# A change to a kernel

A Trainium2 kernel in Tile for eight cores. Each change is traced through the code before it is run; then its result is given, and at the end why.

## The inputs

From the reference program:

~~~python
D_MODEL = 1024
BATCH = 1
SEQ = 256
DEPTH = 2
D_MIX = D_MODEL
D_MLSTM = D_MIX // 2
D_S5 = D_MIX - D_MLSTM
MLSTM_HEADS = 4
MLSTM_HEAD_DIM = D_MLSTM // MLSTM_HEADS
MLSTM_CHUNK = 64
CONV_WIDTH = 4
S5_GROUP = 16
S5_GROUPS = D_S5 // S5_GROUP
S5_STATE = 64
D_FF_DENSE = 2816
N_EXPERTS = 8
TOP_K = 2
D_FF_EXPERT = 3584
N_DENSE = (DEPTH + 1) // 2
N_MOE = DEPTH // 2
RMS_EPS = 1e-6
PROJ_SPLITS = (D_MLSTM, 2 * D_MLSTM, 3 * D_MLSTM, 4 * D_MLSTM,
               4 * D_MLSTM + MLSTM_HEADS, 4 * D_MLSTM + 2 * MLSTM_HEADS)
PROJ_COLS = 4 * D_MLSTM + 2 * MLSTM_HEADS + D_S5
kernel_name = "hybrid_mlstm_s5_moe_trunk"
~~~

The reference program's inputs, by name, type and shape, before any split over the cores:

~~~text
x: bfloat16 [1, 256, 1024]
norm_mix: bfloat16 [2, 1024]
w_in: bfloat16 [2, 1024, 2568]
conv_qk: bfloat16 [2, 4, 1024]
b_igate: bfloat16 [2, 4]
b_fgate: bfloat16 [2, 4]
norm_mlstm: bfloat16 [2, 512]
s5_a_re: bfloat16 [2, 32, 64]
s5_a_im: bfloat16 [2, 32, 64]
s5_log_dt: bfloat16 [2, 32]
s5_b_re: bfloat16 [2, 32, 64, 16]
s5_b_im: bfloat16 [2, 32, 64, 16]
s5_c_re: bfloat16 [2, 32, 16, 64]
s5_c_im: bfloat16 [2, 32, 16, 64]
s5_d: bfloat16 [2, 512]
w_glu: bfloat16 [2, 512, 512]
norm_s5: bfloat16 [2, 512]
w_out: bfloat16 [2, 1024, 1024]
norm_ffn: bfloat16 [2, 1024]
ffn_w_gate: bfloat16 [1, 1024, 2816]
ffn_w_up: bfloat16 [1, 1024, 2816]
ffn_w_down: bfloat16 [1, 2816, 1024]
moe_w_router: bfloat16 [1, 1024, 8]
moe_b_router: bfloat16 [1, 8]
moe_w_gate: bfloat16 [1, 8, 1024, 3584]
moe_w_up: bfloat16 [1, 8, 1024, 3584]
moe_w_down: bfloat16 [1, 8, 3584, 1024]
norm_final: bfloat16 [1024]
~~~

## The kernel

This version passes the check below. Parts that the changes do not touch are left out, as marked.

~~~python
import math
from contextlib import ExitStack
import concourse.bass as bass
from concourse import mybir
F32 = mybir.dt.float32
F16 = mybir.dt.float16
BF16 = mybir.dt.bfloat16
F32R = mybir.dt.float32r
ALU = mybir.AluOpType
ACT = mybir.ActivationFunctionType
AX = mybir.AxisListType
ENG = mybir.EngineType
CORES = ("core_a", "core_b", "hbm")
GROUPS = [list(range(8))]
EPS = 1e-6
L = 4
NCH = 256 // L
NGU = 7
NDN = 5
LNEXP = "natural_log_exp_and_others"
SILU = "silu_and_others"
GELU = "gelu_apprx_tanh_and_others"
EXP = "exp_and_others"
SOFTPLUS = "softplus"
# ... lines 25 to 37 left out
def kernel(tc, ins, outs):
    nc = tc.nc
    V, S, G, T, SP = nc.vector, nc.scalar, nc.gpsimd, nc.tensor, nc.sync
# ... lines 41 to 44 left out
    with es:
        es.enter_context(tc.manual_schedule(engines={ENG.PE, ENG.Activation, ENG.DVE, ENG.SP, ENG.Pool}))
        const = es.enter_context(tc.sbuf_pool(name="const", bufs=1))
        gus = [const.tile([128, 8, 896], BF16, name=f"gus{i}") for i in range(NGU)]
        dns = [const.tile([128, 4, 1024], BF16, name=f"dns{i}") for i in range(NDN - 1)]
        wbig = const.tile([128, 4112], BF16, name="wbig")
# ... lines 51 to 56 left out
        def ps(shape, name, dt=F32):
            return pss.tile(shape, dt, name=name, tag="s")
        def ft(name, tag=None, shape=(128, 256), dt=F32):
            return act.tile(list(shape), dt, name=name, tag=tag or name)
        behind = [None]
        mk = const.tile([1, 4], F32, name="mk")
        def mark():
            behind[0] = G.memset(mk[:], 0.0).ins.name
        def load(eng, out, in_):
            d = eng.dma_start(out=out, in_=in_)
            if behind[0] is not None:
                tc.add_manual_dep(d.ins, behind[0], mybir.DependencyInfo(mybir.DependencyClass.Sync, mybir.DependencyReason.DATA),
                                  reason="bulk loads queue up after the send")
        xin = act.tile([128, 2, 1024], BF16, name="xin", tag="T4")
        for a in range(2):
            SP.dma_start(out=xin[:, a], in_=ins["x"][0, 128 * a:128 * a + 128, :])
        ldt = const.tile([128, 2, 2], BF16, name="ldt")
# ... lines 74 to 77 left out
        vr = const.tile([8, 128], BF16, name="vr")
        vrc = const.tile([16, 128], BF16, name="vrc")
        S.dma_start(out=vr[:], in_=ins["norm_mix"][0].rearrange("(k p) -> k p", p=128))
        cq = ins["conv_qk"][:, :, :].rearrange("l j c -> (l j) c")
        S.dma_start(out=vrc[0:8, :], in_=cq[:, bass.ds(head * 128, 128)])
        S.dma_start(out=vrc[8:16, :], in_=cq[:, bass.ds(head * 128 + 512, 128)])
        vr2 = const.tile([13, 128], BF16, name="vr2")
        NC_ = 514
        wraw, wglu, wout_raw, wif = [], [], [], []
        def load_mix(l, small=True):
            w = wbig[:].rearrange("p (k c) -> p k c", c=NC_)
            wi = ins["w_in"][l].rearrange("(k p) c -> p k c", p=128)
            def part(dst, n, off):
                load(SP, w[:, :, dst:dst + n], wi[:, :, bass.ds(off, n)])
            f8 = wp.tile([128, 8, 8], BF16, name=f"wif{l}", tag="wif")
# ... lines 93 to 101 left out
        def pick_gates(l):
            w, f8 = wraw[l], wif[l]
            for a in range(2):
                V.tensor_copy(w[:, :, 384 + a:385 + a], f8[:, :, bass.ds(head + 4 * a, 1)])
        def load_glu(l):
            g = wp.tile([128, 4, 512], BF16, name=f"wglu{l}", tag="wglu")
            load(SP, g[:], ins["w_glu"][l].rearrange("(k p) c -> p k c", p=128))
            wglu.append(g)
        def load_out(l):
            o = wp.tile([128, 8, 128], BF16, name=f"woutr{l}", tag="woutr")
            load(SP, o[:], ins["w_out"][l].rearrange("(k p) c -> p k c", p=128))
            wout_raw.append(o)
# ... lines 114 to 122 left out
        xown = act.tile([128, 2, 128], BF16, name="xown")
        SP.dma_start(out=xown[:], in_=ins["x"][0][:, bass.ds(pid * 128, 128)].rearrange("(a p) d -> p a d", p=128))
        Q = G
        a_raw = const.tile([128, 2, 2, 2], BF16, name="a_raw")
        b_raw = const.tile([128, 2, 2, 2, 16], BF16, name="b_raw")
        c_raw = const.tile([64, 2, 2, 64], BF16, name="c_raw")
        def load_b(l, eng):
            for ci, kb in enumerate(("s5_b_re", "s5_b_im")):
                eng.dma_start(out=b_raw[:, ci, l], in_=ins[kb][l].rearrange("(j g) p h -> (g p) j h", g=2))
        id32 = const.tile([128, 128], F32, name="id32")
        G.memset(id32[:], 1.0)
        G.affine_select(out=id32[:], in_=id32[:], compare_op=ALU.is_equal, fill=0.0, base=0, pattern=[[-1, 128]], channel_multiplier=1)
        for ci, ka in enumerate(("s5_a_re", "s5_a_im")):
            Q.dma_start(out=a_raw[:, ci], in_=ins[ka][:, :, :].rearrange("l (j g) p -> (g p) l j", g=2))
        mi = const.tile([128, L + NCH], F32, name="mi")
        G.iota(mi[:, 0:L], pattern=[[1, L]], base=1, channel_multiplier=0, allow_small_or_imprecise_dtypes=True)
        G.iota(mi[:, L:], pattern=[[L, NCH]], base=0, channel_multiplier=0, allow_small_or_imprecise_dtypes=True)
        bg = const.tile([128, 2, 2], BF16, name="bg")
# ... lines 141 to 152 left out
        brt = const.tile([128, 8], BF16, name="brt")
        wr_own = const.tile([128, 8], BF16, name="wr_own")
        nfin = const.tile([128, 128], BF16, name="nfin")
# ... lines 156 to 160 left out
        def load_gate(e):
            load(SP, gus[(e + 1) % NGU][:, :, 0:448], ins["moe_w_gate"][0, e].rearrange("(k p) c -> p k c", p=128))
        def load_up(e, k0=0, k1=8):
            wg = gus[(e + 1) % NGU]
            wu = ins["moe_w_up"][0, e].rearrange("(k p) c -> p k c", p=128)
            load(SP, wg[:, k0:k1, 448:896], wu[:, k0:k1])
        def load_gu(e):
            load_gate(e)
            load_up(e)
        def load_dn(e, part=None):
            wd = dns[(e + 1) % NDN]
            if 3 <= e < NDN and part != 1:
                G.memset(wd[0:64, 3], 0.0)
            wsrc = ins["moe_w_down"][0, e, 64:448].rearrange("(k p) c -> p k c", p=128)
            if part != 1:
                load(SP, wd[64:128, 3], ins["moe_w_down"][0, e, 0:64])
                load(SP, wd[:, 0:1], wsrc[:, 0:1])
            if part != 0:
                load(SP, wd[:, 1:3], wsrc[:, 1:3])
        idr = const.tile([128, 128], F32R, name="idr")
        V.tensor_copy(idr[:], id32[:])
        idb = const.tile([128, 128], BF16, name="idb")
        V.tensor_copy(idb[:], id32[:])
        id16 = const.tile([128, 128], F16, name="id16")
        V.tensor_copy(id16[:], id32[:])
        oneb = const.tile([128, 128], BF16, name="oneb")
        V.memset(oneb[:], 1.0)
        one16 = const.tile([128, 128], F16, name="one16")
        V.memset(one16[:], 1.0)
        one32 = const.tile([128, 64], F32, name="one32")
        V.memset(one32[:], 1.0)
        z16 = const.tile([128, 512], F16, name="z16")
        V.memset(z16[:], 0.0)
        mhalf = const.tile([128, 1], F32, name="mhalf")
        V.memset(mhalf[:], -0.5)
        epst = const.tile([128, 3], F32, name="epst")
# ... lines 197 to 199 left out
        mC = const.tile([64, 4], F32, name="mC")
        G.memset(mC[:], 1.0)
        G.affine_select(out=mC[:], in_=mC[:], compare_op=ALU.is_ge, fill=0.0, base=0, pattern=[[-16, 4]], channel_multiplier=1)
        G.affine_select(out=mC[:], in_=mC[:], compare_op=ALU.is_ge, fill=0.0, base=15, pattern=[[16, 4]], channel_multiplier=-1)
        mem = gus[NGU - 1][:].rearrange("p k c -> p (k c)").bitcast(F16)
        abd, LC = mem[:, 0:2208], mem[:, 2208:4416]
        ct = wp.tile([128, 2, 2, 128], F16, name="ct")
# ... lines 207 to 209 left out
        wt_ = [pswm.tile([128, 512], F32, name="pwarm")]
        def warm(n):
            for _ in range(n):
                T.matmul(wt_[0][:], lhsT=z16[:, 0:128], rhs=z16[:], start=True, stop=True)
        ssq0 = const.tile([128, 2], F32, name="ssq0")
        xsq0 = act.tile([128, 1024], BF16, name="xsq0", tag="T3")
# ... lines 216 to 224 left out
        vT = const.tile([128, 24], F32, name="vT")
        vT2 = const.tile([128, 13], F32, name="vT2")
# ... lines 227 to 230 left out
        def late_vectors():
            pv2 = ps([128, 13], "pv2", BF16)
            T.transpose(pv2[:], vr2[:], idb[0:13, 0:13])
            V.tensor_copy(vT2[:], pv2[:])
        warm(7)
        hx0 = act.tile([128, 8, 256], F16, name="hx0", tag="T2")
        def hx0_op(k):
            V.tensor_scalar(hx0[:, k], ptx[k // 4][:, k % 4], vT[:, k:k + 1], None, ALU.mult)
        def rstd(ssq, r=None, raw=False):
            if r is None:
                r = act.tile([128, 2], F32, name="rtok", tag="rtok")
            if raw:
                G.tensor_scalar(r[:], ssq, 1.0 / 1024, EPS, ALU.mult, ALU.add)
                ssq = r[:]
            G.tensor_tensor(r[:], ssq, mhalf[:, 0:1].to_broadcast([128, 2]), ALU.pow)
            return r
        def rbcast(r):
            rq = act.tile([128, 2], F32R, name="rq", tag="rq")
            V.tensor_copy(rq[:], r[:])
            prb = ps([128, 256], "prb")
            for a in range(2):
                T.matmul(prb[:, 128 * a:128 * a + 128], lhsT=rq[:, a:a + 1].to_broadcast([128, 128]), rhs=idr[:], start=True, stop=True)
            rb = ft("rb")
            S.activation(rb[:], prb[:], ACT.Copy)
            return rb
        NM = L + NCH
        MAGIC = 12582912.0
        sc = const.tile([128, 4, 2, NM], F32, name="sc", tag="sc")
        sc16 = const.tile([128, 4, 2, NCH], F16, name="sc16", tag="sc16")
        mag = const.tile([128, 4, L], F32, name="mag")
        pw = const.tile([128, 4, 2, L], F32, name="pw")
        pw16 = const.tile([128, 4, 2, L], F16, name="pw16")
        fk = const.tile([128, 4, 2, L], F32, name="fk")
        a32 = const.tile([128, 2, 2, 2], F32, name="a32")
        adt = const.tile([128, 2, 2, 2], F32, name="adt")
        dt = const.tile([128, 2, 2], F32, name="dt")
        ph = const.tile([128, 4], F32, name="ph")
        pr = const.tile([128, 4], F32, name="pr")
        taus = [None, None]
        def s5_phase(l, between):
            q = slice(2 * l, 2 * l + 2)
            tau = wp.tile([128, 2, 2, NM], F32, name=f"tau{l}", tag="tau")
            tr = wp.tile([128, 2, 2, NM], F32, name=f"tr{l}", tag="D")
            V.tensor_tensor(tau[:, :, 0], mi[:, None, :].to_broadcast([128, 2, NM]), ph[:, q, None].to_broadcast([128, 2, NM]), ALU.mult)
            between()
            V.tensor_scalar(tau[:, :, 1], tau[:, :, 0], 0.25, None, ALU.add)
            between()
            V.tensor_scalar(tr[:], tau[:], MAGIC, MAGIC, ALU.add, ALU.subtract)
            between()
            V.tensor_tensor(tau[:], tau[:], tr[:], ALU.subtract)
            taus[l] = tau
        def s5_sin(l):
            S.activation(sc[:, 2 * l:2 * l + 2], taus[l][:], ACT.Sin, scale=6.283185)
        def s5_zoh(E, l, mid=None):
# ... lines 285 to 287 left out
            zre = const.tile([128, 2], F32, name=f"zre{l}")
            E.tensor_scalar(zre[:], pw[:, q, 0, 0], -1.0, None, ALU.add)
            are, aim = a32[:, 0, l], a32[:, 1, l]
            tmp = const.tile([128, 6, 2], F32, name=f"tmpf{l}")
# ... lines 292 to 303 left out
            t1 = const.tile([128, 2, 2, L], F32, name=f"t1{l}")
# ... lines 305 to 311 left out
        rlam = const.tile([128, 2, 2], F32, name="rlam")
        def s5_copies(E, l):
            q = slice(2 * l, 2 * l + 2)
            E.tensor_copy(pw16[:, q], pw[:, q])
            E.tensor_copy(sc16[:, q], sc[:, q, :, L:])
        def bd(t, off, n):
            v = t[:, off:off + 2112].rearrange("p (j x) -> p j x", x=1056)[:, :, 0:1024]
            return v.rearrange("p j (c k m) -> p j c k m", c=2, k=L)[:, :, :, :, 0:n]
        at = lambda t, j, c, k: t[:, j * 1024 + c * 512 + k * 128:j * 1024 + c * 512 + k * 128 + 128]
        s5w = [None, None]
        def s5_a(E, l):
            m = [act.tile([128, 2, L, 16], F32, name=f"m{i}", tag=t) for i, t in enumerate(("P1", "P2", "Z", "tb"))]
# ... lines 324 to 335 left out
        def s5_bt(l):
            pt = []
            for j in range(2):
                p = ps([128, 2, L, 128], "ptr", F16)
                for c in range(2):
                    for k in range(L):
                        T.transpose(p[:, c, k], at(abd, j, c, k), id16[:])
                pt.append(p)
            return pt
        LB = mem[:, 4416:6464].rearrange("p (j c k m) -> p j c k m", j=2, c=2, k=L)
        def s5_be(pt):
            V.tensor_copy(LB[:, 0], pt[0][:])
            S.activation(LB[:, 1], pt[1][:], ACT.Copy)
        def s5_pad(E, l):
            cpad = act.tile([64, 2, 4, 64], BF16, name=f"cpad{l}")
            for c in range(2):
                E.tensor_tensor(cpad[:, c], c_raw[:, c, l, None, :].to_broadcast([64, 4, 64]), mC[:, :, None].to_broadcast([64, 4, 64]), ALU.mult)
            return cpad
        def s5_c(l, cpad):
            pc = ps([128, 2, 2, 64], "pct", BF16)
            for c in range(2):
                for j in range(2):
                    T.transpose(pc[:, c, j], cpad[:, c, 2 * j:2 * j + 2].rearrange("p a b -> p (a b)"), idb[0:64, 0:64])
            S.activation(ct[:, 0, :, 64:128], pc[:, 0], ACT.Copy)
            S.activation(ct[:, 1, :, 64:128], pc[:, 1], ACT.Copy, scale=-1.0)
        def s5_k(l):
            dsk = act.tile([128, 128], F16, name="dsk", tag="dsk")
# ... lines 363 to 365 left out
            for k in range(L):
# ... lines 367 to 371 left out
                if k == 0:
                    T.matmul(pk[:, k], lhsT=dsk[:], rhs=id16[:], start=False, stop=True)
            return pk
        def s5_d(l, pk):
            LK = mem[:, 6464:6976].rearrange("p (k m) -> p k m", k=L)
            S.activation(LK[:], pk[:], ACT.Copy)
            return LK
        ccs = [None, None]
        def s5_e(E, l, part):
            sh2 = [128, 2, L, 32]
            u = [act.tile(sh2, F16, name=f"us{i}", tag=f"us{i}{part}") for i in range(2)]
            if part == 0:
                ccs[l] = act.tile([128, 2, 2, 32], F16, name="cc", tag="cc")
# ... lines 385 to 392 left out
        def s5_td(E, l):
            TD = wp.tile([128, 2, 2, NCH], F32, name=f"TD{l}", tag="TD")
            for j in range(2):
                E.tensor_scalar(TD[:, :, j], one32[:, None, 0:NCH].to_broadcast([128, 2, NCH]), mag[:, 2 * l + j, L - 1:L], None, ALU.mult)
            E.memset(TD[:, :, :, 0:1], 0.0)
            return TD
        def fold_weights(l):
            wo = wp.tile([128, 4, 128], F16, name=f"wo{l}", tag="wo")
            V.scalar_tensor_tensor(wo[:], wout_raw[l][:, 4:8], 0.5, g_s5(l)[:, :, None].to_broadcast([128, 4, 128]), ALU.mult, ALU.mult)
            return wo
        def fold_conv(l, E):
            cd = wp.tile([128, 2, 4, 128], F16, name=f"cd{l}", tag="cd")
            for a in range(2):
                for j in range(4):
                    c = 8 + 8 * a + 4 * l + j
                    E.tensor_scalar(cd[:, a, j], id16[:], vT[:, c:c + 1], None, ALU.mult)
            return cd
        def allgather(dst, src):
            with tc.collective(replica_groups=GROUPS, shared_outs=[dst[:]], sems=1) as cc:
                (recv,) = cc.sems
                inc = cc.remote_dma_broadcast_einops(dst[:], src[:], remote_sem=recv, repeat="R p f -> S p R f")
                mark()
                cc.wait_inc(recv, inc, acquire=[dst[:]])
        def alltoall(dst, src):
            with tc.collective(replica_groups=GROUPS, shared_outs=[dst[:]], sems=1) as cc:
                (recv,) = cc.sems
                inc = cc.remote_dma_broadcast_einops(dst[:], src, remote_sem=recv, rearrange="R p S f -> S p R f")
                mark()
                cc.wait_inc(recv, inc, acquire=[dst[:]])
        def share(d1, s1, d2, s2):
            with tc.collective(replica_groups=GROUPS, shared_outs=[d1[:], d2[:]], sems=2) as cc:
                ra, rb_ = cc.sems
                i1 = cc.remote_dma_broadcast_einops(d1[:], s1[:], remote_sem=ra, repeat="R p f -> S p R f")
                i2 = cc.remote_dma_broadcast_einops(d2[:], s2[:], remote_sem=rb_, repeat="R p f -> S p R f")
                mark()
                cc.wait_inc(ra, i1, acquire=[d1[:]])
                cc.wait_inc(rb_, i2, acquire=[d2[:]])
        def share_x(x16, x):
            xsq = act.tile([128, 256], BF16, name="xsq", tag="nsq")
            S.activation(xsq[:], x[:], ACT.Square)
            p = ps([128, 2], "pssq")
            for a in range(2):
                T.matmul(p[:, a:a + 1], lhsT=xsq[:, 128 * a:128 * a + 128], rhs=oneb[:, 0:1], start=True, stop=True)
            xs = const.tile([128, 2], F32, name="xs", tag="xs")
            S.activation(xs[:], p[:], ACT.Copy, scale=1.0 / 1024, bias=EPS / 8)
            xT = const.tile([128, 8, 256], F16, name="xT", tag="T1")
            xsa = const.tile([128, 8, 2], F32, name="xsa", tag="xsa")
            share(xT, x16, xsa, xs)
            return xT, xsa
        def share_moe(x16, x):
            xsq = act.tile([128, 256], BF16, name="xsq", tag="nsq")
            S.activation(xsq[:], x[:], ACT.Square)
            p = ps([128, 2, 16], "pssq")
            for a in range(2):
# ... lines 447 to 452 left out
            xs = const.tile([128, 18], F32, name="xsm", tag="sc16")
            S.activation(xs[:, 2:18], p[:, 1], ACT.Copy)
            S.activation(xs[:, 0:2], p[:, 0, 0:2], ACT.Copy, scale=1.0 / 1024, bias=EPS / 8)
            xt = const.tile([128, 256], F16, name="xt16", tag="x16")
            V.tensor_copy(xt[:], pt[:].rearrange("p a d -> p (a d)"))
            xT = const.tile([128, 8, 256], F16, name="xT", tag="T1")
            xsa = const.tile([128, 8, 18], F32, name="xsam", tag="sc")
            share(xsa, xs, xT, xt)
            return xT, xsa
        def ssq_of(xsa):
            ssq = act.tile([128, 2], F32, name="ssq", tag="ssq")
            V.reduce_sum(ssq[:], xsa[:].rearrange("p r a -> p a r"), axis=AX.X)
            return ssq[:]
        def mixer_body(l, hx, r, wm, cd, s5, hook):
            pvv = [ps([128, 130], f"pvv{a}") for a in range(2)]
# ... lines 468 to 470 left out
            gt = act.tile([128, 2, 2], F32, name="gt", tag="gt")
            for a in range(2):
                V.scalar_tensor_tensor(gt[:, :, a], pvv[a][:, 128:130], r[:, a:a + 1], bg[:, :, l], ALU.mult, ALU.add)
            ax = act.tile([128, 2], F32, name="ax", tag="ax")
            S.activation(ax[:], gt[:, 1], ACT.Softplus, scale=-1.0)
            S.preload_act_table_set(EXP)
            pqk = [ps([128, 256], f"pqk{a}") for a in range(2)]
            def qkproj(a, k0, k1):
                for k in range(k0, k1):
                    T.matmul(pqk[a][:], lhsT=wm[:, k, 128 * a:128 * a + 128], rhs=hx[:, k], start=(k == 0), stop=(k == 7))
            def tbcast(c):
                p = ps([128, 256], "ptb")
                for a in range(2):
                    T.matmul(p[:, 128 * a:128 * a + 128], lhsT=c[:, a:a + 1].to_broadcast([128, 128]), rhs=id32[:], start=True, stop=True)
                return p
            qkproj(0, 0, 6)
            rb = rbcast(r)
# ... lines 488 to 492 left out
            vv = act.tile([128, 2, 128], F16, name="vv", tag="vv")
            for a in range(2):
                S.activation(vv[:, a], pvv[a][:, 0:128], ACT.Copy, scale=r[:, a:a + 1])
            pou = ps([128, 256], "pou")
            def uproj(k0, k1):
                for k in range(k0, k1):
                    T.matmul(pou[:, 0:256], lhsT=wm[:, k, 386:514], rhs=hx[:, k], start=(k == 0), stop=(k == 7))
            hook(0)
            pre = act.tile([128, 2, 260], F16, name="pre", tag="pre")
            V.memset(pre[:, :, 0:3], 0.0)
            XP = act.tile([128, 2, 2, NCH], F16, name="XP", tag="XP")
# ... lines 504 to 520 left out
            M = ft("M")
# ... lines 522 to 524 left out
            qt = act.tile([128, 2, 256], F16, name="qt", tag="T3")
            for a in range(2):
                S.activation(qt[:, a], pcv[a][:], ACT.Tanh, scale=0.5)
            gcol = act.tile([128, 2], F32, name="gcol", tag="gcol")
            S.activation(gcol[:], pgc[:, 0:2], ACT.Copy)
            MD = act.tile([128, 2, 128], F32, name="MD", tag="MD")
            V.tensor_tensor(MD[:], M[:].rearrange("p (a t) -> p a t", a=2), tri[:, None, :].to_broadcast([128, 2, 128]), ALU.add)
            qk = act.tile([128, 2, 256], F16, name="qk", tag="qk")
            for a in range(2):
                V.scalar_tensor_tensor(qk[:, a], qt[:, a], 1.0, pcv[a][:], ALU.add, ALU.mult)
            D = act.tile([128, 384], F32, name="D", tag="D")
            S.activation(D[:, 128:256], M[:, 128:256], ACT.Exp, scale=-1.0, bias=gcol[:, 0:1])
            S.activation(D[:, 0:128], MD[:, 0], ACT.Exp, scale=-1.0, bias=gcol[:, 0:1])
            S.activation(D[:, 256:384], MD[:, 1], ACT.Exp, scale=-1.0, bias=gcol[:, 1:2])
            for a in range(2):
                T.matmul(pgc[:, 2 + a:3 + a], lhsT=bm[:, 128 * a:128 * a + 128], rhs=id32[:, 0:1], start=True, stop=True)
            hook(2)
            ou = ft("ou", dt=F16)
            V.tensor_tensor(ou[:], pou[:, 0:256], rb[:], ALU.mult)
            u4 = ou[:].rearrange("p (c i) -> p c i", i=L)
            em = act.tile([128, 2], F32, name="em", tag="em")
            V.tensor_scalar(em[:], pgc[:, 2:4], -27.0, None, ALU.max)
            S.activation(em[:], em[:], ACT.Exp, scale=-2.0, bias=epst[:, 2:3])
            pS = ps([128, 384], "pS")
            T.matmul(pS[:, 0:256], lhsT=qk[:, 1, 0:128], rhs=qk[:, 0, :], start=True, stop=True)
            T.matmul(pS[:, 256:384], lhsT=qk[:, 1, 128:256], rhs=qk[:, 0, 128:256], start=True, stop=True)
            sd = act.tile([128, 384], F16, name="sd", tag="sd")
# ... lines 552 to 557 left out
            P1 = act.tile([128, 2, 2, NCH], F32, name="P1", tag="P1")
            P2 = act.tile([128, 2, 2, NCH], F32, name="P2", tag="P2")
# ... lines 560 to 566 left out
            pn = ps([128, 256], "pn")
            T.matmul(pn[:], lhsT=vv[:, 0], rhs=sd[:, 0:256], start=True, stop=False)
            T.matmul(pn[:, 128:256], lhsT=vv[:, 1], rhs=sd[:, 256:384], start=False, stop=True)
            for a in range(2):
                for i in range(a + 1):
                    c = 128 * (a + i)
                    T.matmul(ptm[:, 1, a:a + 1], lhsT=sd[:, c:c + 128], rhs=one16[:, 0:1], start=(i == 0), stop=(i == a))
            warm(3)
            dn = act.tile([128, 2], F32, name="dn", tag="dn")
            V.tensor_tensor(P1[:, 0], P1[:, 0], P2[:, 0], ALU.add)
            V.tensor_copy(dn[:], ptm[:, 1])
            V.tensor_tensor(P1[:, 1], P1[:, 1], P2[:, 1], ALU.subtract)
            nsq = ft("nsq", dt=BF16)
            S.activation(nsq[:], pn[:], ACT.Square)
            so = act.tile([64, 256], F32, name="so", tag="so")
            S.activation(so[:], ou[0:64], ACT.Tanh, scale=0.5)
            G.tensor_scalar(so[:], so[:], 0.5, 0.5, ALU.mult, ALU.add)
            hook(3)
            TD = s5[2]
            V.scalar_tensor_tensor(dn[:], dn[:], EPS, dn[:], ALU.mult, ALU.mult)
            V.scalar_tensor_tensor(dn[:], dn[:], 1e-19, em[:], ALU.add, ALU.max)
            Z = act.tile([128, 2, 2, NCH], F16, name="Z16", tag="Z16")
# ... lines 589 to 592 left out
            LK = s5[1]
# ... lines 594 to 596 left out
            rr = act.tile([128, 2], F32R, name="rr", tag="rr")
            G.tensor_tensor(rr[:], dn[:], mhalf[:, 0:1].to_broadcast([128, 2]), ALU.pow)
            py = ps([128, 256], "py")
            py4 = py[:].rearrange("p (c i) -> p c i", i=L)
            for k in range(L):
                T.matmul(py4[:, :, k:], lhsT=LK[:, k], rhs=u4[:, :, 0:L - k], start=(k == 0), stop=False)
            warm(4)
            R1 = act.tile([128, 2, 2, NCH], F16, name="R1", tag="R1")
            R2 = act.tile([128, 2, 2, NCH], F16, name="R2", tag="R2")
# ... lines 606 to 611 left out
            A1 = act.tile([64, 256], F32, name="A1", tag="xg")
# ... lines 613 to 616 left out
            for i in range(L):
                for c in range(2):
                    for j in range(2):
                        T.matmul(py4[:, :, i], lhsT=at(LC, j, c, i), rhs=XP[:, c, j], start=False, stop=(i == L - 1 and c == 1 and j == 1))
            pay = act.tile([128, 256], F16, name=f"pay{l}", tag="pay")
            V.tensor_tensor(pay[0:64], prr[0:64], A1[:], ALU.mult)
            S.activation(pay[64:128], py[64:128], ACT.Gelu_apprx_tanh)
            ev = act.tile([128, 8, 256], F16, name=f"ev{l}", tag="T2")
            allgather(ev, pay)
            return ev, pay
        def mixer_out(l, ev, xc, wo, g, mid):
            evr = ev[:].rearrange("p (a b) t -> p a b t", b=2)
            hg = act.tile([128, 8, 256], F16, name="hg", tag="T3")
# ... lines 630 to 636 left out
            yy = act.tile([128, 8, 256], F16, name="yy", tag="T4")
            ysT = yy[:, 0:4]
            ysq = yy[:, 4:8].bitcast(BF16)
            sgs = [act.tile([128, 2, 256], F16, name="sg", tag=t) for t in ("pre", "qk")]
            for o in range(4):
# ... lines 642 to 644 left out
                sg = sgs[o // 2][:, o % 2]
                S.activation(sg, pz[:], ACT.Tanh, scale=0.5)
                V.scalar_tensor_tensor(ysT[:, o], sg, 1.0, gT[:, o], ALU.add, ALU.mult)
                V.tensor_tensor(ysq[:, o], ysT[:, o], ysT[:, o], ALU.mult)
# ... lines 649 to 653 left out
            for k in range(4):
                T.matmul(pq[:], lhsT=oneb[:], rhs=ysq[:, k], start=(k == 0), stop=(k == 3))
                if k < 3:
                    T.matmul(px2[:], lhsT=wo[:, k], rhs=ysT[:, k], start=(k == 0), stop=False)
            T.matmul(px2[:], lhsT=wo[:, 3], rhs=ysT[:, 3], start=False, stop=True)
            r5 = ft("r5", "gg")
            S.activation(r5[:], pq[:], ACT.Ln, scale=0.25 / 512, bias=epst[:, 0:1])
            S.activation(r5[:], r5[:], ACT.Exp, scale=-0.5)
            xA = ft("xA", "M")
            V.tensor_tensor(xA[:], px[:], xc, ALU.add)
            V.tensor_tensor(r5[:], px2[:], r5[:], ALU.mult)
            xn = const.tile([128, 256], F32, name=f"xmix{l}", tag="xB")
            V.tensor_tensor(xn[:], xA[:], r5[:], ALU.add)
            x16 = const.tile([128, 256], F16, name="x16", tag="x16")
            V.tensor_scalar(x16[:], xn[:], g, None, ALU.mult)
            return xn, x16
        S.activation(dt[:], ldt[:], ACT.Exp)
        S.activation(xsq0[:], xin[:, 0], ACT.Square, accum_out=ssq0[:, 0:1])
        V.tensor_copy(a32[:], a_raw[:])
        V.tensor_tensor(adt[:], a32[:], dt[:, None].to_broadcast([128, 2, 2, 2]), ALU.mult)
        adtf = adt[:, 0].rearrange("p l j -> p (l j)")
        V.tensor_tensor(mag[:], mi[:, None, 0:L].to_broadcast([128, 4, L]), adtf[:, :, None].to_broadcast([128, 4, L]), ALU.mult)
# ... lines 676 to 681 left out
        s5_sin(0)
        S.activation(xsq0[:], xin[:, 1], ACT.Square, accum_out=ssq0[:, 1:2])
        V.tensor_copy(vT[:, 0:8], pv[:, 0:8])
        pick_gates(0)
# ... lines 686 to 688 left out
        lam = const.tile([128, 2, 2, 2], F32, name="lam")
# ... lines 690 to 695 left out
        tri = const.tile([128, 128], F32, name="tri")
        G.memset(tri[:], 0.0)
        G.affine_select(out=tri[:], in_=tri[:], compare_op=ALU.is_ge, fill=1e30, base=0, pattern=[[1, 128]], channel_multiplier=-1)
        r0 = act.tile([128, 2], F32, name="rtok", tag="rtok")
        rstd(ssq0[:], r0, raw=True)
        s5_zoh(G, 0)
        s5_a(G, 0)
# ... lines 703 to 729 left out
        xc0 = const.tile([128, 256], F32, name="xc0", tag="xA_")
        p = ps([128, 256], "ptxo", BF16)
        for a in range(2):
            T.transpose(p[:, 128 * a:128 * a + 128], xown[:, a], idb[:])
        S.activation(xc0[:], p[:], ACT.Copy)
        S.preload_act_table_set(SILU)
        s5_phase(1, lambda: None)
# ... lines 737 to 739 left out
        trib = const.tile([128, 128], BF16, name="trib")
        G.memset(trib[:], 1.0)
        G.affine_select(out=trib[:], in_=trib[:], compare_op=ALU.is_ge, fill=0.0, base=0, pattern=[[1, 128]], channel_multiplier=-1)
        iosl = const.tile([128, 512], F16, name="iosl")
        G.iota(iosl[:], pattern=[[1, 512]], base=1, channel_multiplier=0, allow_small_or_imprecise_dtypes=True)
        io8 = const.tile([128, 8], F32, name="io8")
        G.iota(io8[:], pattern=[[1, 8]], base=0, channel_multiplier=0, allow_small_or_imprecise_dtypes=True)
        def s5_rest():
            s5_zoh(G, 1)
            s5_copies(G, 1)
        warm(12)
        x1, x16 = mixer_out(0, ev, xc0[:], wo0, go_ffn(0), s5_rest)
        xT1, xsa = share_x(x16, x1)
# ... lines 753 to 761 left out
        S.preload_act_table_set(SILU)
        warm(7)
        hx = xT1
        H = act.tile([128, 3, 256], F16, name="H", tag="D")
        rb = None
        pgs = []
        for i in range(3):
# ... lines 769 to 774 left out
            if i == 0:
                r = rstd(ssq_of(xsa))
                rb = rbcast(r)
        for i in range(3):
            m = 128 if i < 2 else 96
            gu_ = act.tile([128, 2, 256], F32, name="gu", tag="xg")
# ... lines 781 to 785 left out
        par = act.tile([128, 8, 256], F16, name="par", tag="T3")
# ... lines 787 to 792 left out
        for b in range(4):
            if b % 2:
                V.tensor_copy(par[:, 2 * b:2 * b + 2], pbs[b][:])
            else:
                S.activation(par[:, 2 * b:2 * b + 2], pbs[b][:], ACT.Copy)
        rcv = act.tile([128, 8, 256], F16, name="rcv", tag="T2")
        alltoall(rcv, par[:])
        load_dn(0)
        load_dn(1, 1)
        s5_c(1, cpad1)
        s5_be(s5_bt(1))
        warm(10)
        pm2 = ps([128, 256], "psm")
        for k in range(8):
            T.matmul(pm2[:], lhsT=id16[:], rhs=rcv[:, k], start=(k == 0), stop=(k == 7))
        warm(4)
        x2 = const.tile([128, 256], F32, name="x2", tag="xA_")
        V.tensor_tensor(x2[:], pm2[:], x1[:], ALU.add)
        x16 = const.tile([128, 256], F16, name="x16b", tag="x16")
# ... lines 812 to 815 left out
        LK1 = s5_d(1, s5_k(1))
        warm(3)
        hx = xT2
        r1 = rstd(ssq_of(xsa))
        for part in range(2):
            s5_e(G, 1, part)
# ... lines 822 to 824 left out
        wo1 = fold_weights(1)
        warm(11)
        x3, x16 = mixer_out(1, ev, x2[:], wo1, go_ffn(1), lambda: None)
        xall3, xsa = share_moe(x16, x3)
        x3_16 = const.tile([128, 256], F16, name="x3_16")
# ... lines 830 to 835 left out
        NS = 512
        mp = es.enter_context(tc.sbuf_pool(name="mp", bufs=1))
# ... lines 838 to 840 left out
        def ps(shape, name, dt=F32):
            return psm.tile(shape, dt, name=name, tag="s")
        S.preload_act_table_set(SILU)
        gps = [ps([128, 2, 256], f"gps{i}") for i in range(4)]
        for b in (1, 2, 3):
            for _ in range(2):
                T.matmul(gps[b][:], lhsT=z16[:, 0:128], rhs=z16[:], start=True, stop=True)
        Ya = psd.tile([128, 4, 256], F32, name="Ya")
        Yb = psd.tile([128, 4, 256], F32, name="Yb")
        for h in (0, 2):
            T.matmul(Ya[:, h:h + 2], lhsT=z16[:, 0:128], rhs=z16[:], start=True, stop=True)
        Hs = [mp.tile([128, 4, 256], BF16, name=f"H{i}") for i in range(2)]
        ss = mp.tile([128, 18], F32, name="ssm")
        V.reduce_sum(ss[:], xsa[:].rearrange("p r a -> p a r"), axis=AX.X)
        r = mp.tile([128, 2], F32, name="rm")
        rstd(ss[:, 0:2], r)
        lg = mp.tile([128, 2, 8], F32, name="lg")
        for a in range(2):
            V.scalar_tensor_tensor(lg[:, a], ss[:, 2 + 8 * a:10 + 8 * a], r[:, a:a + 1], brt[:], ALU.mult, ALU.add)
        mx = mp.tile([128, 2, 8], F32, name="mx")
        ix = mp.tile([128, 2, 8], mybir.dt.uint32, name="ix")
# ... lines 862 to 865 left out
        ixf = mp.tile([128, 2, 2], F32, name="ixf")
        V.tensor_copy(ixf[:], ix[:, :, 0:2])
        EE = mp.tile([128, 2, 2, 8], F32, name="EE")
        sh4 = [128, 2, 2, 8]
        V.tensor_tensor(EE[:], io8[:, None, None, :].to_broadcast(sh4), ixf[:, :, :, None].to_broadcast(sh4), ALU.is_equal)
        Mk = mp.tile([128, 2, 8], BF16, name="Mk")
        V.tensor_tensor(Mk[:], EE[:, :, 0], EE[:, :, 1], ALU.add)
        xtok = mp.tile([128, 2, 8, 128], BF16, name="xtok")
        xa3 = xall3[:].rearrange("p k (a d) -> p a k d", a=2)
        S.activation(xtok[:, 0], xa3[:, 0], ACT.Copy, scale=r[:, 0:1])
        V.tensor_scalar(xtok[:, 1], xa3[:, 1], r[:, 1:2], None, ALU.mult)
        pcn = gps[0][:, 0, 0:24].rearrange("p (a e) -> p a e", a=3)
        T.matmul(pcn[:, 0], lhsT=trib[:], rhs=Mk[:, 0], start=True, stop=True)
        T.matmul(pcn[:, 1], lhsT=oneb[:], rhs=Mk[:, 0], start=True, stop=False)
        T.matmul(pcn[:, 1], lhsT=trib[:], rhs=Mk[:, 1], start=False, stop=True)
        T.matmul(pcn[:, 2], lhsT=oneb[:], rhs=Mk[:, 0], start=True, stop=False)
        T.matmul(pcn[:, 2], lhsT=oneb[:], rhs=Mk[:, 1], start=False, stop=True)
        ci = [mp.tile([1, 8], mybir.dt.int32, name=f"ci{i}") for i in range(2)]
        V.tensor_scalar(ci[0][:], pcn[0:1, 2], 1.0, None, ALU.max)
        pe = mp.tile([128, 2, 8], F32, name="pe")
        V.tensor_tensor(pe[:], pcn[:, 0:2], Mk[:], ALU.mult)
        cnt = mp.tile([128, 3, 8], F32, name="cnt")
        base = mp.tile([128, 2, 8], F32, name="base")
        Pe = mp.tile([128, 3, 2, 256], BF16, name="Pe")
        def onehot(e):
            for a in range(2):
                (V if e < 2 else G).tensor_scalar(Pe[:, e % 3, a], iosl[:, 0:256], pe[:, a, e:e + 1], None, ALU.is_equal)
        onehot(0)
        why = "counts are sums of one-hot rows clamped to at least 1 and offsets are their prefix sums"
        ld = lambda eng, ap, lo, hi: nc.values_load_multi_w_load_instructions(
            ap, engines=[eng], min_val=lo, max_val=hi, skip_runtime_bounds_check_because=why)[1]
        nreg = {en: ld(en, ci[0][0:1, :], 1, 256) for en in (ENG.PE, ENG.Activation, ENG.DVE)}
        V.tensor_copy(cnt[:], pcn)
        V.tensor_tensor_scan(base[:, 1], one32[:, 0:8], cnt[:, 2], 0.0, ALU.mult, ALU.add)
        V.tensor_tensor(base[:, 0], base[:, 1], cnt[:, 2], ALU.subtract)
        V.tensor_copy(ci[1][:], base[0:1, 0])
        YT = mp.tile([128, 8, 768], F16, name="YT")
        XGs = [mp.tile([128, 8, 256], BF16, name=f"XG{i}") for i in range(3)]
        sls = [mp.tile([128, 4, 256], F16, name="slm")] * 2
        Yt = mp.tile([128, 8, 256], F16, name="Yt")
        for t in (sls[0], Yt):
            G.memset(t[:], 0.0)
        for t in Hs:
            G.memset(t[0:64, 3], 0.0)
        one = (1, 1)
        def setn(e):
            T.move_shape([T.shape_register(e % 4)], [((1, nreg[ENG.PE][e]), one, one, one)])
        def gather(e):
            sr = T.shape_register(e % 4)
            XG = XGs[e % 3]
            for k in range(8):
                for a in range(2):
                    T.matmul((Ya, Yb)[k // 4][:, k % 4].shape_from_register(sr), lhsT=xtok[:, a, k], rhs=Pe[:, e % 3, a].shape_from_register(sr), start=(a == 0), stop=(a == 1))
            for eng, en, Y, h, f in ((S, ENG.Activation, Ya, 0, lambda o, i: S.activation(o, i, ACT.Copy)), (V, ENG.DVE, Yb, 4, lambda o, i: V.tensor_copy(o, i))):
                q = eng.shape_register(e % 2)
                eng.move_shape([q], [((1, nreg[en][e]), (256, 4), one, one)])
                f(XG[:, h:h + 4].shape_from_register(q), Y[:].shape_from_register(q))
        def gu(e, grp):
            w, XG, H, sl_ = gus[(e + 1) % NGU], XGs[e % 3], Hs[e % 2], sls[e % 2]
            sr = T.shape_register(e % 4)
            for ti in (range(4) if grp == 0 else range(4, 7)):
                for k in range(8):
                    T.matmul(gps[ti // 2][:, ti % 2].shape_from_register(sr), lhsT=w[:, k, 128 * ti:128 * ti + 128],
                             rhs=XG[:, k].shape_from_register(sr), start=(k == 0), stop=(k == 7))
            if grp == 0:
                n = nreg[ENG.Activation][e]
                e2, e1 = S.shape_register(2), S.shape_register(3)
                S.move_shape([e2], [((1, n), (256, 2), one, one)])
                S.move_shape([e1], [((1, n), one, one, one)])
                for hi, d0, p0, b, q in ((0, 0, 64, 0, 0), (64, 0, 0, 0, 1), (64, 3, 0, 0, 0), (0, 2, 64, 1, 0), (64, 1, 0, 1, 0)):
                    two = (hi, d0) in ((0, 0), (64, 1))
                    o, i_ = (sl_[hi:hi + 64, d0:d0 + 2], gps[b][p0:p0 + 64, 0:2]) if two else (sl_[hi:hi + 64, d0], gps[b][p0:p0 + 64, q])
                    S.activation(o.shape_from_register(e2 if two else e1), i_.shape_from_register(e2 if two else e1), ACT.Silu)
                V.tensor_tensor(H[64:128, 3], sl_[64:128, 3], gps[1][64:128, 1], ALU.mult)
            else:
                V.tensor_tensor(H[:, 0:2], sl_[:, 0:2], gps[2][:], ALU.mult)
                V.tensor_tensor(H[:, 2], sl_[:, 2], gps[3][:, 0], ALU.mult)
        def down(e):
            wd, H = dns[(e + 1) % NDN], Hs[e % 2]
            sr = T.shape_register(e % 4)
            for d in range(8):
                for i in range(4):
                    T.matmul((Ya, Yb)[d // 4][:, d % 4].shape_from_register(sr), lhsT=wd[:, i, 128 * d:128 * d + 128],
                             rhs=H[:, i].shape_from_register(sr), start=(i == 0), stop=(i == 3))
            if e == 7:
                q = V.shape_register(3)
                V.move_shape([q], [((1, nreg[ENG.DVE][e]), (256, 4), one, one)])
                V.tensor_copy(Yt[:, 4:8].shape_from_register(q), Yb[:].shape_from_register(q))
                S.activation(YT[:, 0:4, bass.ds(oreg[ENG.Activation][e], 256)], Ya[:], ACT.Copy)
                V.tensor_copy(YT[:, 4:8, bass.ds(oreg[ENG.DVE][e], 256)], Yt[:, 4:8])
                return
            for eng, en, Y, h, f in ((S, ENG.Activation, Ya, 0, lambda o, i: S.activation(o, i, ACT.Copy)), (V, ENG.DVE, Yb, 4, lambda o, i: V.tensor_copy(o, i))):
                q = eng.shape_register(3)
                eng.move_shape([q], [((1, nreg[en][e]), (256, 4), one, one)])
                f(Yt[:, h:h + 4].shape_from_register(q), Y[:].shape_from_register(q))
        def compact(e):
            V.tensor_copy(YT[:, :, bass.ds(oreg[ENG.DVE][e], 256)], Yt[:])
        p12 = mp.tile([128, 2, 2], F32, name="p12")
        def gates():
            dd = mp.tile([128, 2], F32, name="ddm")
            V.tensor_tensor(dd[:], mx[:, :, 1], mx[:, :, 0], ALU.subtract)
            S.activation(dd[:], dd[:], ACT.Tanh, scale=0.5)
            V.tensor_scalar(p12[:, :, 1], dd[:], 0.5, 0.5, ALU.mult, ALU.add)
            V.tensor_scalar(p12[:, :, 0], dd[:], -0.5, 0.5, ALU.mult, ALU.add)
        Wt = mp.tile([128, 4, 256], F16, name="Wt")
        pos = mp.tile([128, 2, 2], F32, name="pos")
        Pm = mp.tile([128, 2, NS], F16, name="Pm")
        Pa = mp.tile([128, 2, NS], F16, name="Pa")
        def positions():
            V.tensor_tensor(cnt[:, 0:2], cnt[:, 0:2], base[:, None, 0].to_broadcast([128, 2, 8]), ALU.add)
            prd = mp.tile([128, 2, 2, 8], F32, name="prd")
            V.tensor_tensor(prd[:], EE[:], cnt[:, 0:2, None, :].to_broadcast(sh4), ALU.mult)
            V.reduce_sum(pos[:], prd[:], axis=AX.X)
        def scatter(a):
            for q in range(2):
                V.tensor_scalar(Pm[:, q], iosl[:], pos[:, a, q:q + 1], p12[:, a, q:q + 1], ALU.is_equal, ALU.mult)
            G.tensor_tensor(Pa[:, a], Pm[:, 0], Pm[:, 1], ALU.add)
        def scatter_t():
            pw_ = ps([128, 4, 256], "pwt", F16)
            for c in range(4):
                for a in range(2):
                    T.transpose(pw_[:, c, 128 * a:128 * a + 128], Pa[:, a, 128 * c:128 * c + 128], id16[:])
            S.activation(Wt[:], pw_[:], ACT.Copy)
        setn(0)
        gather(0)
        onehot(1)
        setn(1)
        for e in range(8):
            if e + 2 < 8:
                onehot(e + 2)
            if e in (1, 2):
                scatter(e - 1)
            gu(e, 0)
            if e == 0:
                gather(1)
                gates()
                oreg = {en: ld(en, ci[1][0:1, :], 0, 512) for en in (ENG.DVE, ENG.Activation)}
                positions()
            if e > 0:
                down(e - 1)
                if e - 1 + NDN < 8:
                    load_dn(e - 1 + NDN)
            if e + 2 < 8:
                setn(e + 2)
            gu(e, 1)
            if e == 0:
                load_gu(7)
            if e + 2 < 8:
                gather(e + 2)
            if e > 0:
                compact(e - 1)
        late = gus[4][:].rearrange("p k c -> p (k c)").bitcast(F16)
        rcvs = [late[:, 2048 * h:2048 * h + 2048].rearrange("p (r s) -> p r s", s=256) for h in range(2)]
        alltoall(rcvs[0], YT[:, :, 0:256])
        down(7)
        alltoall(rcvs[1], YT[:, :, 256:512])
        scatter_t()
        wt_[0] = ps([128, 512], "pwarm2")
        warm(16)
        pts = [ps([128, 2, 128], f"pty{i}") for i in range(2)]
        for c in range(4):
            for k in range(8):
                T.matmul(pts[c // 2][:, c % 2], lhsT=rcvs[c // 2][:, k, 128 * (c % 2):128 * (c % 2) + 128], rhs=id16[:], start=(k == 0), stop=(k == 7))
        ysl = mp.tile([128, 4, 128], F16, name="ysl")
        V.tensor_copy(ysl[:, 0:2], pts[0][:])
        S.activation(ysl[:, 2:4], pts[1][:], ACT.Copy)
        pos_ = [ps([128, 128], f"po{a}") for a in range(2)]
        for a in range(2):
            T.matmul(pos_[a][:], lhsT=x3_16[:, 128 * a:128 * a + 128], rhs=id16[:], start=True, stop=False)
            for c in range(4):
                T.matmul(pos_[a][:], lhsT=Wt[:, c, 128 * a:128 * a + 128], rhs=ysl[:, c], start=False, stop=(c == 3))
        xf = mp.tile([128, 256], F16, name="xf")
        xfs = mp.tile([128, 2], F32, name="xfs")
        fsq = mp.tile([128, 2, 128], BF16, name="fsq")
        for a in range(2):
            V.tensor_tensor(xf[:, 128 * a:128 * a + 128], pos_[a][:], nfin[:], ALU.mult)
            S.activation(fsq[:, a], pos_[a][:], ACT.Square, accum_out=xfs[:, a:a + 1])
        xall = late[:, 4096:6144].rearrange("p (r s) -> p r s", s=256)
        xfa = mp.tile([128, 8, 2], F32, name="xfa")
        V.tensor_scalar(xfs[:], xfs[:], 1.0 / 1024, EPS / 8, ALU.mult, ALU.add)
        share(xall, xf, xfa, xfs)
        fr = mp.tile([128, 2], F32, name="fr")
        V.reduce_sum(fr[:], xfa[:].rearrange("p r a -> p a r"), axis=AX.X)
        rstd(fr[:], fr)
        yo = gus[5][:].rearrange("p k c -> p (k c)")[:, 0:2048].rearrange("p (a r d) -> p a r d", a=2, r=8)
        V.tensor_scalar(yo[:, 0], xall[:, :, 0:128], fr[:, 0:1], None, ALU.mult)
        S.activation(yo[:, 1, 0:3], xall[:, 0:3, 128:256], ACT.Copy, scale=fr[:, 1:2])
        G.tensor_scalar(yo[:, 1, 3:5], xall[:, 3:5, 128:256], fr[:, 1:2], None, ALU.mult)
        V.tensor_scalar(yo[:, 1, 5:8], xall[:, 5:8, 128:256], fr[:, 1:2], None, ALU.mult)
        for a, q in ((0, SP), (1, S)):
            q.dma_start(out=outs[0][0, 128 * a:128 * a + 128, :], in_=yo[:, a].rearrange("p r d -> p (r d)"))
~~~

## The check

Each version is built for the chip and then run in the instruction-level simulator with its race detector on. The run must end, and the outputs must be finite and agree with the reference within bounds. A version can fail by a data race, a semaphore race, a deadlock, NaN or inf, wrong values, a read of memory that it has not written, or a refusal by the build. The simulator fills memory that was never written with NaN and refuses most reads of bytes that still belong to an earlier tile. Tile gives a tile its slot at its first write; tiles of one tag take their slots in the order in which the code first writes them, while other ready work may be reordered; a deadlock over slots is found when the kernel is built.

## Change 1, to the kernel above

~~~diff
--- before.py
+++ after.py
@@ -880,6 +880,8 @@
         T.matmul(pcn[:, 1], lhsT=trib[:], rhs=Mk[:, 1], start=False, stop=True)
         T.matmul(pcn[:, 2], lhsT=oneb[:], rhs=Mk[:, 0], start=True, stop=False)
         T.matmul(pcn[:, 2], lhsT=oneb[:], rhs=Mk[:, 1], start=False, stop=True)
+        for _ in range(3):
+            T.matmul(Ya[:, 0:2], lhsT=z16[:, 0:128], rhs=z16[:], start=True, stop=True)
         ci = [mp.tile([1, 8], mybir.dt.int32, name=f"ci{i}") for i in range(2)]
         V.tensor_scalar(ci[0][:], pcn[0:1, 2], 1.0, None, ALU.max)
         pe = mp.tile([128, 2, 8], F32, name="pe")
@@ -899,6 +901,8 @@
         V.tensor_tensor_scan(base[:, 1], one32[:, 0:8], cnt[:, 2], 0.0, ALU.mult, ALU.add)
         V.tensor_tensor(base[:, 0], base[:, 1], cnt[:, 2], ALU.subtract)
         V.tensor_copy(ci[1][:], base[0:1, 0])
+        ci7 = mp.tile([1, 1], mybir.dt.int32, name="ci7")
+        V.tensor_scalar(ci7[:], base[0:1, 0, 7:8], -256.0, None, ALU.add)
         YT = mp.tile([128, 8, 768], F16, name="YT")
         XGs = [mp.tile([128, 8, 256], BF16, name=f"XG{i}") for i in range(3)]
         sls = [mp.tile([128, 4, 256], F16, name="slm")] * 2
@@ -951,14 +955,18 @@
                 q = V.shape_register(3)
                 V.move_shape([q], [((1, nreg[ENG.DVE][e]), (256, 4), one, one)])
                 V.tensor_copy(Yt[:, 4:8].shape_from_register(q), Yb[:].shape_from_register(q))
-                S.activation(YT[:, 0:4, bass.ds(oreg[ENG.Activation][e], 256)], Ya[:], ACT.Copy)
-                V.tensor_copy(YT[:, 4:8, bass.ds(oreg[ENG.DVE][e], 256)], Yt[:, 4:8])
+                S.activation(YT2[:, 0:4, bass.ds(oreg7[ENG.Activation], 256)], Ya[:], ACT.Copy)
+                V.tensor_copy(YT2[:, 4:8, bass.ds(oreg7[ENG.DVE], 256)], Yt[:, 4:8])
                 return
             for eng, en, Y, h, f in ((S, ENG.Activation, Ya, 0, lambda o, i: S.activation(o, i, ACT.Copy)), (V, ENG.DVE, Yb, 4, lambda o, i: V.tensor_copy(o, i))):
                 q = eng.shape_register(3)
                 eng.move_shape([q], [((1, nreg[en][e]), (256, 4), one, one)])
                 f(Yt[:, h:h + 4].shape_from_register(q), Y[:].shape_from_register(q))
         def compact(e):
+            if e == 6:
+                S.activation(YT[:, 0:4, bass.ds(oreg[ENG.Activation][e], 256)], Yt[:, 0:4], ACT.Copy)
+                V.tensor_copy(YT[:, 4:8, bass.ds(oreg[ENG.DVE][e], 256)], Yt[:, 4:8])
+                return
             V.tensor_copy(YT[:, :, bass.ds(oreg[ENG.DVE][e], 256)], Yt[:])
         p12 = mp.tile([128, 2, 2], F32, name="p12")
         def gates():
@@ -1000,6 +1008,7 @@
                 gather(1)
                 gates()
                 oreg = {en: ld(en, ci[1][0:1, :], 0, 512) for en in (ENG.DVE, ENG.Activation)}
+                oreg7 = {en: ld(en, ci7[0:1, :], 0, 256)[0] for en in (ENG.DVE, ENG.Activation)}
                 positions()
             if e > 0:
                 down(e - 1)
@@ -1016,14 +1025,18 @@
                 compact(e - 1)
         late = gus[4][:].rearrange("p k c -> p (k c)").bitcast(F16)
         rcvs = [late[:, 2048 * h:2048 * h + 2048].rearrange("p (r s) -> p r s", s=256) for h in range(2)]
+        YT2 = gus[6][:].rearrange("p k c -> p (k c)").bitcast(F16)[:, 0:4096].rearrange("p (k s) -> p k s", s=512)
         alltoall(rcvs[0], YT[:, :, 0:256])
+        V.tensor_copy(YT2[:, :, 0:256], YT[:, :, 256:512])
         down(7)
-        alltoall(rcvs[1], YT[:, :, 256:512])
+        alltoall(rcvs[1], YT2[:, :, 0:256])
         scatter_t()
         wt_[0] = ps([128, 512], "pwarm2")
-        warm(16)
+        warm(5)
         pts = [ps([128, 2, 128], f"pty{i}") for i in range(2)]
         for c in range(4):
+            if c == 2:
+                warm(2)
             for k in range(8):
                 T.matmul(pts[c // 2][:, c % 2], lhsT=rcvs[c // 2][:, k, 128 * (c % 2):128 * (c % 2) + 128], rhs=id16[:], start=(k == 0), stop=(k == 7))
         ysl = mp.tile([128, 4, 128], F16, name="ysl")
@@ -1032,25 +1045,26 @@
         pos_ = [ps([128, 128], f"po{a}") for a in range(2)]
         for a in range(2):
             T.matmul(pos_[a][:], lhsT=x3_16[:, 128 * a:128 * a + 128], rhs=id16[:], start=True, stop=False)
-            for c in range(4):
+            for c in range(2):
+                T.matmul(pos_[a][:], lhsT=Wt[:, c, 128 * a:128 * a + 128], rhs=ysl[:, c], start=False, stop=False)
+        for a in range(2):
+            for c in range(2, 4):
                 T.matmul(pos_[a][:], lhsT=Wt[:, c, 128 * a:128 * a + 128], rhs=ysl[:, c], start=False, stop=(c == 3))
         xf = mp.tile([128, 256], F16, name="xf")
         xfs = mp.tile([128, 2], F32, name="xfs")
         fsq = mp.tile([128, 2, 128], BF16, name="fsq")
         for a in range(2):
             V.tensor_tensor(xf[:, 128 * a:128 * a + 128], pos_[a][:], nfin[:], ALU.mult)
-            S.activation(fsq[:, a], pos_[a][:], ACT.Square, accum_out=xfs[:, a:a + 1])
+            S.activation(fsq[:, a], pos_[a][:], ACT.Square, scale=1.0 / 32, accum_out=xfs[:, a:a + 1])
         xall = late[:, 4096:6144].rearrange("p (r s) -> p r s", s=256)
         xfa = mp.tile([128, 8, 2], F32, name="xfa")
-        V.tensor_scalar(xfs[:], xfs[:], 1.0 / 1024, EPS / 8, ALU.mult, ALU.add)
         share(xall, xf, xfa, xfs)
         fr = mp.tile([128, 2], F32, name="fr")
         V.reduce_sum(fr[:], xfa[:].rearrange("p r a -> p a r"), axis=AX.X)
-        rstd(fr[:], fr)
+        G.tensor_scalar(fr[:], fr[:], EPS, -0.5, ALU.add, ALU.pow)
         yo = gus[5][:].rearrange("p k c -> p (k c)")[:, 0:2048].rearrange("p (a r d) -> p a r d", a=2, r=8)
         V.tensor_scalar(yo[:, 0], xall[:, :, 0:128], fr[:, 0:1], None, ALU.mult)
-        S.activation(yo[:, 1, 0:3], xall[:, 0:3, 128:256], ACT.Copy, scale=fr[:, 1:2])
-        G.tensor_scalar(yo[:, 1, 3:5], xall[:, 3:5, 128:256], fr[:, 1:2], None, ALU.mult)
-        V.tensor_scalar(yo[:, 1, 5:8], xall[:, 5:8, 128:256], fr[:, 1:2], None, ALU.mult)
+        S.activation(yo[:, 1, 0:4], xall[:, 0:4, 128:256], ACT.Copy, scale=fr[:, 1:2])
+        V.tensor_scalar(yo[:, 1, 4:8], xall[:, 4:8, 128:256], fr[:, 1:2], None, ALU.mult)
         for a, q in ((0, SP), (1, S)):
             q.dma_start(out=outs[0][0, 128 * a:128 * a + 128, :], in_=yo[:, a].rearrange("p r d -> p (r d)"))
~~~

### Trace

1. Hunks, in order.
 - Three `T.matmul(Ya[:, 0:2], …z16…)` follow the `pcn` matmuls. They touch the first PSUM bank of `Ya`.
 - `ci7`, a new int32 [1,1], holds `base[0:1, 0, 7:8] - 256`.
 - `down(7)` writes `YT2` at `oreg7` instead of `YT` at `oreg[...][7]`.
 - `compact(6)` is split between ScalarE (rows 0:4) and VectorE (rows 4:8).
 - `oreg7` is loaded from `ci7` on DVE and ACT, range 0 to 256.
 - `YT2` is a [128, 8, 512] F16 view of `gus[6]`. VectorE copies `YT[:, :, 256:512]` into its first half, and the second `alltoall` sends that half.
 - `warm(16)` becomes `warm(5)`, plus `warm(2)` at `c == 2`.
 - The `pos_` accumulation is reordered into two passes.
 - The norm moves 1/1024 into `scale=1.0 / 32` and EPS into a `G.tensor_scalar` with `pow`.
 - The last `yo` parts are divided 4 and 4 between ScalarE and VectorE.

2. Extra matmuls on `Ya`. `Ya` is [128, 4, 256] F32, so 4096 bytes and two banks; `Ya[:, 0:2]` is 512 fp32, exactly one bank. The operands are the zero tile `z16`, as in the earlier `for h in (0, 2)` fill. Could they destroy a result? The first real result there is `gather(0)`, traced later and also on TensorE, and its `a == 0` matmul has `start=True`. `pcn` lies in `gps[0]`, another bank, so VectorE's read of `pcn` does not meet these writes. The zeros keep every column of `Ya` written.

3. `ci7` value. `base[:, 0]` is the exclusive prefix sum of `cnt[:, 2]`. There are 256 tokens with two distinct experts each, so the total is 512 and no count exceeds 256. Hence base7 = 512 − c7 lies in [256, 512], and `ci7` lies in [0, 256], the declared range. The fp32 arithmetic on these integers is exact. `base` is written before `ci7` and afterwards only read, by `ci[1]` and `positions()`.

4. `oreg7`. `ld` returns a list, indexed `[e]` elsewhere, and `[0]` takes the only element. It is assigned at `e == 0`; the sole reader, `down(7)`, is called after the loop, where `YT2` also exists. Inside the loop `down(e - 1)` reaches at most 6, so neither closure name is used early. The largest slice is 256 + 256 = 512, the width of `YT2`.

5. `YT2` storage. `gus[6]` has 8 × 896 = 7168 two-byte elements, and 4096 are taken. Who else uses it? Expert e uses `gus[(e + 1) % 7]`: e = 5 gives 6, e = 6 gives 0, e = 7 gives 1. The in-loop `load_gu(7)` therefore fills `gus[1]`. The last printed reader of `gus[6]` is `gu(5, 1)`; the VectorE copy follows it in the code, and Tile orders the overwrite after those reads because the view belongs to the same tile. `late` is `gus[4]` and `yo` is `gus[5]`, hence disjoint. The S5 views in `mem` precede the load for expert 5.

6. Does the copy `YT2[:, :, 0:256] <- YT[:, :, 256:512]` read written columns? Experts 0 to 6 write [base_e, base_e + 256), a chain without gaps ending at base6 + 256. Column 511 is covered when base6 ≥ 256, that is c6 + c7 ≤ 256. Balanced counts of 64 give base6 = 384 and coverage to 640. Only a half share of all routing going to experts 6 and 7 would expose unwritten columns. The counts are not printed, so this stays a small data-dependent risk. Even then `down(7)` starts at base7 ≤ base6 + 256 and would overwrite those columns before the send.

7. Contents of the second send. Old columns 256 to base7 come from the copy. Expert 7 writes `YT2` from base7 − 256 through base7, which is at least 256, so all remaining columns are replaced. At c7 = 64, base7 = 448: copy columns 0:192 stay, and 192:448 are expert 7's. The surplus columns of `Ya` and `Yt` are finite from the zero fills and earlier experts. The first send reads `YT` 0:256, where expert 7 has no row. Both engines' writes to `YT2` overlap the copy, and Tile orders them from the tile's access history.

8. `compact(6)`. Rows 0:4 and 4:8 together cover what the single copy covered. `Yt` was filled by ScalarE and VectorE in `down(6)`, traced just before, so the reads have recorded producers. Does `down(7)` overwrite `Yt` too soon? It writes `Yt[:, 4:8]` on VectorE, the engine that reads this half in `compact(6)`; the write-after-read is tracked. Source and destination are SBUF F16 with the same shape, legal on ScalarE. The later send and copy depend on both writers.

9. PSUM slots at the end. `Ya` and `Yb` occupy four banks; the creation of `psm` is in left-out lines, but its four `gps` tiles are live together. First writes keep the order `pwt`, `pwarm2`, `pty0`, `pty1`, `po0`, `po1`. `pwarm2` now lives until `warm(2)`, which precedes the first write of `pty1`. With four slots, `po0` reuses `pwt` after the `Wt` copy and `po1` reuses `pwarm2` after its last matmul. Both releases lie earlier on their queues, hence no cycle. If the pool is larger, the demand is easier still.

10. `pos_` order. For each `a`: the identity matmul with `start=True`, c = 0, 1, then c = 2, 3 with `stop` at 3. Both groups are open together, so one could clear the other's bits. The Trainium skill's PSUM page confines a clear to one bank and the quadrants written; `po0` and `po1` are separate PSUM tiles, each padded to a bank. Sums agree with the old version.

11. Norm. Square of x/32 is x²/1024, so `accum_out` holds the scaled sum. Formerly eight shares of EPS/8 were added; now `fr + EPS` is raised to −0.5 once. These are equal. `xfs` is still written before `share`. The operand `fr` is SBUF fp32, legal memory for GpSimd, and the kernel already uses two-op `G.tensor_scalar` and GpSimd `pow`, though separately; the Trainium skill does not say whether the immediate form of `pow` has a restriction.

12. `yo[:, 1]` ranges 0:4 and 4:8 cover all eight blocks, and `yo[:, 0]` is unchanged, so the output DMAs read complete data.

13. Forecast: a pass. The riskiest new access is expert 7's dynamic write into `YT2`; it is closed by `V.tensor_scalar(ci7[:], base[0:1, 0, 7:8], -256.0, None, ALU.add)` with base7 in [256, 512], and by `gus[6]` having its last weight use at expert 5. Remaining doubt: extreme routing in step 6 and the `pow` form in step 11.

Verdict before the run: it passes the check (chance of passing: 86 in 100).

### Result

The version was refused by the build.

~~~text
AssertionError: tensor_scalar on nc.gpsimd: op0=add and op1=pow must each be one of bypass, add, subtract, mult, max, min, is_equal, is_gt, is_ge, is_le, is_lt, the Pool engine's TENSOR_SCALAR op set (neuron-cc: NCC_IXCG966 "Instruction engine check failed (Pool)"; a bit-vector op pair is a Vector-engine-only form there, NCC_IBIR766). not_equal and the bit-vector ops run on nc.vector.tensor_scalar; divide, pow, mod and abs_max on neither engine's tensor_scalar
~~~

## Trying a fix

The message rejects a `tensor_scalar` on `nc.gpsimd` whose op0 is add and op1 is pow, since pow is outside the Pool engine's set for that instruction. The pair is built by the change's line `G.tensor_scalar(fr[:], fr[:], EPS, -0.5, ALU.add, ALU.pow)`. Step 11 only doubted this form. The message adds that pow runs on neither engine's `tensor_scalar`, so moving the line to VectorE cures nothing. The kernel's other powers, in `rstd` and for `rr`, are `G.tensor_tensor` with `mhalf` as exponent, and no other printed line has the slip. A repair has to supply `(fr + EPS) ** -0.5` from accepted forms: an add alone on GpSimd, then `rstd(fr[:], fr)`. Adding EPS there keeps the change's single addition after the sum; the `scale=1.0 / 32` stays.

~~~diff
--- before.py
+++ after.py
@@ -1062,5 +1062,6 @@
         fr = mp.tile([128, 2], F32, name="fr")
         V.reduce_sum(fr[:], xfa[:].rearrange("p r a -> p a r"), axis=AX.X)
-        G.tensor_scalar(fr[:], fr[:], EPS, -0.5, ALU.add, ALU.pow)
+        G.tensor_scalar(fr[:], fr[:], EPS, None, ALU.add)
+        rstd(fr[:], fr)
         yo = gus[5][:].rearrange("p k c -> p (k c)")[:, 0:2048].rearrange("p (a r d) -> p a r d", a=2, r=8)
         V.tensor_scalar(yo[:, 0], xall[:, :, 0:128], fr[:, 0:1], None, ALU.mult)
~~~

Add with `None` as second operand is the form that `s5_zoh` uses on GpSimd, and `rstd` issues the `tensor_tensor` power that the passing kernel already ran on `fr`. Both work in place on one tile, as the raw branch of `rstd` does, and no space is added. The build stopped before any run, so `YT2`, `ci7`, the moved warm matmuls and the uncovered columns under extreme routing are still untested; they carry the remaining doubt. Chance of passing: 87 in 100.

The patched version passed the check.

The run confirms that the add alone followed by `rstd(fr[:], fr)` builds and that the outputs agree with the reference; the patched version was not run on a chip. The patch cures the fault. It gives up only the fusion of add and power into one instruction. In the raw branch of `rstd` only the power works in place, since its `tensor_scalar` reads `ssq` and writes `r`; a `G.tensor_scalar` in place is printed for `so`. The old `V.tensor_scalar` on `xfs` with `EPS / 8` before `share` was another place to add epsilon. No hunk of the change was tested alone.

## Why change 1 failed

The rule that decides the case comes from the build's message: an op must belong to the set of the instruction form that carries it, and being accepted in another form on the same engine does not admit it. The message names no shape, dtype or value.

Before the change these lines kept to that rule. `xfs` got its epsilon on VectorE by mult and add, and `rstd(fr[:], fr)` then took the power in a form that the build accepts.

On a chip. The build refuses this version, so no program exists and nothing reaches a chip.

The trace in hindsight. Step 11 went wrong. It reached the line and wrote that "the kernel already uses two-op `G.tensor_scalar` and GpSimd `pow`, though separately", then left the immediate form of `pow` as remaining doubt. It assumed without checking that two legal forms combine into a third. The printed `rstd` was the warning: with `raw=True` it does mult and add in `G.tensor_scalar`, then spends a separate `G.tensor_tensor` on `pow` with a broadcast `mhalf`, a constant tile kept for that purpose. No `tensor_scalar` printed in the kernel before the change, on either engine, uses `pow`. That pattern suggests the limit; the op list itself must be known.

Step 13 forecast a pass, which was false. It named the `YT2` write as the riskiest access and put the new instruction form only among the remaining doubts.

Step 9's "four slots" is not printed for `psm`, but it follows from the code: the four one-bank `gps` tiles are live together, and `Ya` and `Yb` take the other four of the eight banks. The figures of steps 3, 5 and 11 recount correctly: base7 in [256, 512], `YT2` with 4096 of 7168 elements, and equal EPS totals. The patched version keeps the copy of step 6 and passed with the drawn inputs; that says nothing of routing in which experts 6 and 7 take more than 256 of the 512 places.

To carry over. When a change folds an ALU op into another instruction form on the same engine, check the op against that form's own op set. `pow` accepted in GpSimd `tensor_tensor` does not make it legal in `tensor_scalar`.
